# A change to a kernel

A Trainium2 kernel in raw Bass. Each change is traced through the code before it is run; then its result is given, and at the end why.

## The inputs

From the reference program:

~~~python
D_MODEL = 1024
BATCH = 1
SEQ = 256
DEPTH = 2
PLE_DIM = 256
NSA_HEADS = 8
NSA_HEAD_DIM = 64
NSA_GROUPS = 2
NSA_Q_PER_GROUP = NSA_HEADS // NSA_GROUPS
CMP_BLOCK = 32
CMP_STRIDE = 16
CMP_HIDDEN = 4 * NSA_HEAD_DIM
SLC_BLOCK = 64
N_SELECT = 16
WINDOW = 512
Q_BLOCK = 128
RET_HEADS = 4
RET_HEAD_DIM = 128
RET_CHUNK = 128
ROPE_BASE = 10000.0
D_FF = 4 * D_MODEL
EPS = 1e-6
MASK_VALUE = -1e30
FORCE_SCORE = 1e4
NSA_Q_W = NSA_HEADS * NSA_HEAD_DIM
NSA_KV_W = NSA_GROUPS * NSA_HEAD_DIM
NSA_GATE_W = 3 * NSA_HEADS
RET_W = RET_HEADS * RET_HEAD_DIM
IN_SPLITS = (NSA_Q_W, NSA_KV_W, NSA_KV_W, NSA_KV_W, NSA_KV_W, NSA_KV_W, NSA_KV_W, NSA_GATE_W,
             RET_W, RET_W, RET_W, RET_W, D_MODEL, D_MODEL)
D_IN = sum(IN_SPLITS)
HEAD_DIM = 64
MIX_WIDTH = D_MODEL
SB_WIDTH = MIX_WIDTH // 2
SB_HEADS = SB_WIDTH // HEAD_DIM
SSM_WIDTH = MIX_WIDTH - SB_WIDTH
SSM_GROUP = 16
SSM_GROUPS = SSM_WIDTH // SSM_GROUP
SSM_STATE = 64
DSA_HEADS = MIX_WIDTH // HEAD_DIM
def setup_inputs(seed=0):
    out = dict(first_inputs(seed))
    for name, value in second_inputs(seed + 1).items():
        if name != "x":
            out[name + "_2"] = value
    return out
def setup_inputs(seed=0):
    import zlib
    import numpy as np
    out = dict(_drawn_inputs(seed))
    spreads = {}
    factors = {'nsa_q_norm': 3.943,
     'nsa_k_norm': 3.636,
     'cmp_pos_k': 6.391,
     'cmp_pos_v': 2.844,
     'norm_ple': 3.099,
     'ssm_log_dt_2': 45.424,
     'ssm_lam_re_2': 64.0,
     'ssm_lam_im_2': 41.56,
     'ssm_b_re_2': 58.056,
     'ssm_b_im_2': 51.784,
     'ssm_c_re_2': 50.904,
     'ssm_c_im_2': 56.312,
     'ssm_b_glu_2': 53.031}
    for name, (base, spread) in spreads.items():
        noise = np.random.default_rng([zlib.crc32(name.encode()), seed]).standard_normal(out[name].shape)
        drawn = base * np.exp(spread * noise) if base else spread * noise
        out[name] = __import__('jax').numpy.asarray(drawn.astype(out[name].dtype))
    for name, factor in factors.items():
        out[name] = (out[name] * factor).astype(out[name].dtype)
    return out
~~~

## The kernel

This version passes the check below. Parts that the changes do not touch are left out, as marked.

~~~python
from contextlib import ExitStack
import numpy as np
import concourse.bass as bass
from concourse import mybir
F32 = mybir.dt.float32
F32R = mybir.dt.float32r
ALU = mybir.AluOpType
ACT = mybir.ActivationFunctionType
AX_X = mybir.AxisListType.X
P = 128
S = 256
TT = S // P
D = 1024
KT = D // P
DEPTH = 2
# ... lines 16 to 18 left out
SLOT = 4096
RING = 3
# ... lines 21 to 32 left out
SSM_G, SSM_C, SSM_N = 32, 16, 64
SJ = SSM_G * SSM_N // P
# ... lines 35 to 99 left out
TILES = [f"in{c}" for c in range(N_IN)] + ["up_nsa", "up_ret", "out0", "out1"] + _mlp_tiles("")
# ... lines 101 to 111 left out
TILES2 = ["sb3", "sb0", "sb1", "sb2", "sbo0", "sbo1"]
# ... lines 113 to 115 left out
SPLITS = [f"in{c}" for c in range(N_IN)] + ["up_nsa", "up_ret"] + ["out0", "out1"] + _mlp_tiles("") + ["gate0", "gate1"]
SPLITS2 = ["sbo0", "sbo1"] + _mlp_tiles("A.") + ["dso0", "dso1"] + _mlp_tiles("B.")
def _places(splits):
# ... lines 119 to 127 left out
    turn = [name for name in splits if name not in late]
    places = {name: late[name] if name in late else pairs[turn.index(name) % 2] for name in splits}
    mixed = {"sbo0": ("b4a", "b4b"), "sbo1": ("tab0", "tab1")}
    places.update((name, first[name]) for name in splits if name in first)
    places.update((name, mixed[name]) for name in splits if name in mixed)
    return places
PLACES, PLACES2 = _places(SPLITS), _places(SPLITS2)
# ... lines 135 to 137 left out
class Signal:
    def __init__(self, sem, per_layer, start=0):
        self.sem, self.per_layer, self.start = sem, per_layer, start
# ... lines 141 to 147 left out
class Steps:
    def __init__(self, where):
        self.where, self.count, self.last = where, {}, None
    def up(self, signal, by=1):
        self.count[signal] = self.count.get(signal, 0) + by
        self.last = signal
        return signal.sem
    def at(self, signal, n):
        return self.where.value(signal, n)
    def reached(self):
        return self.at(self.last, self.last.start + self.count[self.last])
    def check(self):
        bad = {s.sem.name: (n, s.per_layer) for s, n in self.count.items() if n != s.per_layer}
# ... lines 161 to 172 left out
class Kit:
    def __init__(self, mm, tp, next_tile, tile_done, turn_rows, rows_by_tile, units_by_tile, rows_by_split, mlp, finish,
                 turn_token, project, next_split, wait_split, products, tile):
        self.mm, self.tp, self.next_tile, self.tile_done = mm, tp, next_tile, tile_done
        self.turn_rows, self.rows_by_tile, self.units_by_tile = turn_rows, rows_by_tile, units_by_tile
        self.rows_by_split, self.mlp, self.finish = rows_by_split, mlp, finish
        self.turn_token, self.project = turn_token, project
# ... lines 180 to 188 left out
def program(nc, ctx, I, out):
# ... lines 190 to 195 left out
    def sig(name, per_layer=0, start=0):
        return Signal(ctx.enter_context(nc.semaphore(name)), per_layer, start)
    ring = [sb(f"ring{i}", [P, SLOT]) for i in range(RING)]
# ... lines 199 to 206 left out
    tiny = sb("tiny", [P, 512])
# ... lines 208 to 225 left out
    HALF = SLOT // 2
    w_hi = {name: digits(f"w_hi_{name}", buffer, lo, HALF)
# ... lines 228 to 250 left out
    for kind, j0, nj, place in W1_PARTS:
# ... lines 252 to 286 left out
    tile_in = [sig(f"tile_in{r}", 16 * len(TILES) // RING) for r in range(RING)]
# ... lines 288 to 290 left out
    act_step, dve_step, pool_step = sig("act_step", 62), sig("dve_step", 60), sig("pool_step", 23)
# ... lines 292 to 302 left out
    silu_ready = sig("silu_ready", 1)
    yr_sq, yr_ss, yr_rr, yr_ready = sig("yr_sq", 1), sig("yr_ss", 1), sig("yr_rr", 1), sig("yr_ready", 1)
    merge_ready = sig("merge_ready", 2)
    up_ready, up_saved = sig("up_ready", 8), sig("up_saved", 8)
# ... lines 307 to 312 stand in the diff
    ln_mv, x_turned = sig("ln_mv"), sig("x_turned")
    w_hi_ready = sig("w_hi_ready", 2 * len(SPLITS))
    pool_share = sum(name in POOL_SPLITS for name in SPLITS)
    w_lo_ready = sig("w_lo_ready", 2 * (len(SPLITS) - pool_share))
# ... lines 317 to 320 left out
    ff2_ready, ff2_saved = sig("ff2_ready", 4), sig("ff2_saved", 4)
# ... lines 322 to 330 left out
    def mlp_nth(pre):
        return 1 if pre == "B." else 0
    def w_tile(n, shape):
        k, m = shape
        return ring[n % RING][:, 0:k * m].rearrange("p (k n) -> p k n", k=k)
    block = ctx.enter_context(nc.Block())
    def pe_kit(pe, st, wide_, aux_, tiles, splits, places):
        tile = {"at": 0, "owed": 0, "st": st}
        def pay(ins):
            ins.then_inc(tile["st"].up(tile_used, tile["owed"]), tile["owed"])
            tile.update(owed=0, st=st)
        def mm(o, lhsT, rhs, start, stop, signal=None):
# ... lines 343 to 353 left out
        def next_tile(name, k, m):
            n = tile["at"]
            assert tiles[n] == name
            pe.wait_ge(tile_in[n % RING].sem, st.at(tile_in[n % RING], 16 * (n // RING + 1)))
            tile["at"] += 1
            return w_tile(n, (k, m))
        def tile_done():
            tile["owed"] += 1
# ... lines 362 to 372 left out
        def turn_token(t, half, ready, count):
            pe.wait_ge(ready.sem, st.at(ready, count))
            o = scores[:, (2 * t + half) * BANK:(2 * t + half + 1) * BANK]
            for k in range(4):
                lo = (4 * half + k) * P
                tp(o[:, k * P:(k + 1) * P], x[:, t, lo:lo + P], signal=turned if k == 3 else None)
        def project(names, pieces, saved, counts):
            w = []
            for i in range(4):
# ... lines 382 to 389 left out
                for k in range(KT):
                    last = k == KT - 1
                    if t == 0 and k % (KT // 2) == 0:
                        wait_split(names[c], k // (KT // 2))
                    if (i, k) in pieces:
# ... lines 395 to 402 stand in the diff
                pe.wait_ge(line.saved.sem, st.at(line.saved, nth))
                for j in range(k):
                    mm(b[:, 0:m], xT[:, j, t * P:(t + 1) * P], w[:, j, c0:c0 + m], j == 0, j == k - 1,
                       line.ready if j == k - 1 else None)
        def units_by_tile(line, names, w, col=0):
            for n, name in enumerate(names):
# ... lines 409 to 415 left out
        def wait_split(name, half):
            signal, n = lower_digits(name, splits)
            pe.wait_ge(signal.sem, st.at(signal, 2 * n + half + 1))
        def next_split(name, k, m):
            next_tile(name, k, m)
            halves = [w_hi[place][:, 0:k * m // 2].rearrange("p (k n) -> p k n", k=k // 2) for place in places[name]]
            lo = w_lo[(tile["at"] - 1) % RING][:, 0:k * m].rearrange("p (k n) -> p k n", k=k)
# ... lines 423 to 427 left out
        def rows_by_split(line, names, name, turned=None, counts=(0, 0), m=BANK, between=None, pieces={}):
            lo, hi = next_split(name, KT, m)
            for t, fill in enumerate(names):
# ... lines 431 to 445 left out
            tile_done()
        def mlp(pre, turns, between=None, second_token=None, between_at=3, last_turn=None):
            def ff1_by_token():
                lo, hi = next_split(f"{pre}ff1.0", KT, BANK)
                wait_split(f"{pre}ff1.0", 1)
# ... lines 451 to 461 stand in the diff
                                 wide_.ready if last else None)
                tile_done()
            def turn_hidden():
                for t in range(TT):
                    pe.wait_ge(wide_.saved.sem, st.at(wide_.saved, wide_.nth_save(f"{pre}f{t}")))
# ... lines 467 to 469 left out
            def ff1(n):
                name = f"{pre}ff1.{n}"
                lo, hi = next_split(name, KT, BANK)
                o = []
                for q in range(2):
                    b, nth = wide_.next(f"{pre}f{2 * n + q}")
# ... lines 476 to 508 left out
            def ff2(n):
                lo, hi = next_split(f"{pre}ff2.{n}", 4, D)
                wait_split(f"{pre}ff2.{n}", 1)
                pe.wait_ge(hid_lo_ready.sem, st.at(hid_lo_ready, FB // 2 * mlp_nth(pre) + 2 * n + 2))
# ... lines 513 to 535 left out
        return Kit(mm, tp, next_tile, tile_done, turn_rows, rows_by_tile, units_by_tile, rows_by_split, mlp, finish,
                   turn_token, project, next_split, wait_split, products, tile)
# ... lines 538 to 555 left out
        pe, st = head.pe, head.st
# ... lines 557 to 567 left out
    def pe_layer(pe, st, head, following):
        wide_, aux_, kit = head.wide, head.aux, head.kit
        mm, tp, next_tile, tile_done = kit.mm, kit.tp, kit.next_tile, kit.tile_done
# ... lines 571 to 767 left out
        next_split, wait_split, products = kit.next_split, kit.wait_split, kit.products
# ... lines 769 to 788 left out
        def turn(t, half):
            kit.turn_token(t, half, out_saved, 2 * t + half + 1)
# ... lines 791 to 793 left out
        def turn_fed(n):
            t, half = divmod(n, 2)
            pe.wait_ge(ff2_saved.sem, st.at(ff2_saved, 2 * t + 2))
# ... lines 797 to 805 left out
        def second_factor(t):
            if t == 0:
                pe.wait_ge(ple_in.sem, st.at(ple_in, 16))
            for c in range(2):
                n = 2 * t + c
                pe.wait_ge(ff2_saved.sem, st.at(ff2_saved, n + 1))
# ... lines 812 to 820 left out
    def act_rsqrt(st, act, dst, src, scale, eps, signal=None, power=-0.5):
        act.activation(dst, src, ACT.Ln, bias=eps_col[eps], scale=scale).then_inc(st.up(act_step), 1)
        act.wait_ge(st.last.sem, st.reached())
        act.activation(dst, dst, ACT.Exp, scale=power).then_inc(st.up(signal or act_step), 1)
# ... lines 825 to 828 left out
    def act_norm(st, act, signal=None, power=-0.5, squares=gate_t):
# ... lines 830 to 833 left out
    def act_split(st, act, tiles, splits, name, halves=(0, 1)):
        n = tiles.index(name)
        act.wait_ge(tile_in[n % RING].sem, st.at(tile_in[n % RING], 16 * (n // RING + 1)))
        places, width = PLACES if splits is SPLITS else PLACES2, split_halves(name)
        for h in halves:
            place = places[name][h]
            earlier = [tiles.index(o) for o in splits[:splits.index(name)] if place in places[o]]
            before = [TILES.index(o) - len(TILES) for o in SPLITS if place in PLACES[o]]
            n_used = (before + earlier)[-1] + 1 + RING if before + earlier else 0
            if n_used > 0:
                act.wait_ge(tile_used.sem, st.at(tile_used, n_used))
            act.activation(w_hi[place][:, 0:width], ring[n % RING][:, h * width:(h + 1) * width], ACT.Copy) \
                .then_inc(st.up(w_hi_ready), 1)
    def lower_digits(name, splits):
        mine = [n for n in splits if (n in POOL_SPLITS) == (name in POOL_SPLITS)]
        return (w_lo_pool if name in POOL_SPLITS else w_lo_ready), mine.index(name)
    def lower_split(st, eng, tiles, splits, name):
        for h in range(2):
            lower_half(st, eng, tiles, splits, name, h)
    def lower_half(st, eng, tiles, splits, name, h):
        n, nth = tiles.index(name), splits.index(name)
        signal, _ = lower_digits(name, splits)
        places, width = PLACES if splits is SPLITS else PLACES2, split_halves(name)
        c = slice(h * width, (h + 1) * width)
        eng.wait_ge(w_hi_ready.sem, st.at(w_hi_ready, 2 * nth + h + 1))
        eng.tensor_tensor(w_lo[n % RING][:, c], ring[n % RING][:, c], w_hi[places[name][h]][:, 0:width].bitcast(F32), ALU.subtract) \
            .then_inc(st.up(signal), 1)
    def hidden_pairs(name):
        kind, _, num = name.rpartition(".")
        return (2 * int(num), 2 * int(num) + 1) if kind.endswith("ff1") else ()
    def act_relu(st, act, src, at, tok, signal):
        hi, h = (v[:, at, tok] for v in (hid_hi, hid_f))
        act.activation(h, src, ACT.Relu).then_inc(st.up(signal), 1)
# ... lines 867 to 869 left out
        act.activation(hi, h, ACT.Copy).then_inc(st.up(hid_hi_ready), 1)
    def act_mlp_by_token(st, act, wide_, pre, tiles, splits):
        def save_rows(t):
# ... lines 873 to 880 stand in the diff
            act.wait_ge(hid_turned.sem, st.at(hid_turned, TT * mlp_nth(pre) + t + 1))
            act_relu(st, act, bank[2 + t].rearrange("p (f t) -> p f t", t=P), slice(0, 4), slice(t * P, (t + 1) * P), act_step)
        act_mlp(st, act, wide_, pre, tiles, splits, 1)
    def act_mlp(st, act, wide_, pre, tiles, splits, done=0):
        order = _mlp_tiles(pre)
        for here, ahead in list(zip(order, order[1:]))[done:]:
            if here != f"{pre}ff1.1" or not done:
                act_split(st, act, tiles, splits, ahead)
            for f in hidden_pairs(here):
                b, nth = wide_.next(f"{pre}f{f}")
# ... lines 891 to 897 left out
                act.activation(hi, h, ACT.Copy).then_inc(st.up(hid_hi_ready), 1)
    def dve_mlp_by_token(st, dve, pre, tiles, splits):
        lower_split(st, dve, tiles, splits, f"{pre}ff1.1")
        lower_split(st, dve, tiles, splits, f"{pre}ff2.0")
        for t in range(TT):
            hi, lo, h = (v[:, 0:4, t * P:(t + 1) * P] for v in (hid_hi, hid_lo, hid_f))
            dve.wait_ge(hid_hi_ready.sem, st.at(hid_hi_ready, FB // 2 * mlp_nth(pre) + t + 1))
            dve.tensor_tensor(lo, h, hi.bitcast(F32), ALU.subtract).then_inc(st.up(hid_lo_ready), 1)
        dve_mlp(st, dve, pre, tiles, splits, 1)
    def dve_mlp(st, dve, pre, tiles, splits, done=0):
        order = _mlp_tiles(pre)
        for here, ahead in list(zip(order, order[1:]))[done:]:
            if here != f"{pre}ff1.1" or not done:
                lower_split(st, dve, tiles, splits, ahead)
            for f in hidden_pairs(here):
                at = hid_slot(2 * f)
                hi, lo, h = (v[:, at:at + 2, :] for v in (hid_hi, hid_lo, hid_f))
                dve.wait_ge(hid_hi_ready.sem, st.at(hid_hi_ready, FB // 2 * mlp_nth(pre) + f + 1))
                dve.tensor_tensor(lo, h, hi.bitcast(F32), ALU.subtract).then_inc(st.up(hid_lo_ready), 1)
    def act_layer(act, st, following):
        wide_, aux_ = wide.again(WIDE), aux.again(AUX)
        def save_half(c, t):
# ... lines 920 to 922 left out
            act.activation(z[:, t, c * BANK:c * BANK + m], b[:, 0:m], ACT.Copy, scale=nrr[:, t:t + 1]).then_inc(st.up(wide_.saved), 1)
# ... lines 924 to 926 left out
        def exps(b):
# ... lines 928 to 931 left out
            for n in range(2 * nh):
                act.activation(e[:, n, :], view[:, n, :], ACT.Exp, bias=mx[:, n:n + 1],
                                     accum_out=sums[:, n:n + 1]) \
# ... lines 935 to 942 stand in the diff
            act.wait_ge(ple_added.sem, st.at(ple_added, 0))
            act_norm(st, act)
            act.wait_ge(st.last.sem, st.reached())
        for c in range(3):
            save_half(c, 0)
            act_split(st, act, TILES, SPLITS, f"in{c + 2}")
# ... lines 949 to 961 left out
        act_split(st, act, TILES, SPLITS, "in5")
        save_chunk(4)
        act_split(st, act, TILES, SPLITS, "in6")
# ... lines 965 to 972 left out
        for u in range(2):
            act.activation(kcd[:, u, :], kv[:, 0:DH], ACT.Copy, scale=krr).then_inc(st.up(kc_ready if u else act_step), 1)
# ... lines 975 to 1000 left out
        def save_retained(t):
            b, nth = wide_.next(f"yr{t}")
            act.wait_ge(wide_.ready.sem, st.at(wide_.ready, nth))
            act.activation(z[:, t, Z_RQ:Z_RQ + 512], b, ACT.Copy).then_inc(st.up(wide_.saved), 1)
# ... lines 1005 to 1030 left out
        for n in range(4):
# ... lines 1032 to 1034 left out
            act.activation(hi, h, ACT.Copy).then_inc(st.up(ht_high), 1)
# ... lines 1036 to 1039 left out
        act.wait_ge(ff2_saved.sem, st.at(ff2_saved, 4))
# ... lines 1041 to 1062 left out
        st, dve = head.st, head.dve
        t, half = divmod(n, 2)
# ... lines 1065 to 1078 left out
        t, half = divmod(n, 2)
# ... lines 1080 to 1085 left out
    def dve_layer(dve, st, head, following):
# ... lines 1087 to 1126 left out
        def save_probs(b, n):
            bk, nth = aux_.next(f"pt{b}.{n}")
            dve.wait_ge(aux_.ready.sem, st.at(aux_.ready, nth))
# ... lines 1130 to 1138 stand in the diff
            dve.wait_ge(cols_saved.sem, 1)
        else:
            head.turned(2)
# ... lines 1142 to 1148 left out
        for g in range(GROUPS):
            rows_ = slice(64 * g, 64 * g + 64)
            for l in range(2):
                pos = (cols if g == l else cols_turned)[rows_, C_POS:C_POS + 32].rearrange("p (k j) -> p k j", k=2)
                o = zb2[64 * l:64 * l + 64]
                for kind in range(2):
                    for jh in range(2):
                        n = NCMP - jh
                        src = bz[rows_, kind, 16 * jh:16 * jh + 16 * n].rearrange("p (n j l) -> p l j n", j=8, l=2)[:, l]
                        tt(o[:, kind, 8 * jh:8 * jh + 8, g, 0:n], src, bc(pos[:, kind, 8 * jh:8 * jh + 8], 2, n), ALU.add) \
                            .then_inc(st.up(dve_step), 1)
                tt(o[:, :, 8:16, g, NCMP - 1], bz[rows_, :, S - 1:S].broadcast_to([64, 2, 8]), pos[:, :, 8:16], ALU.add) \
# ... lines 1161 to 1303 left out
        def mix(n):
# ... lines 1305 to 1361 left out
        for n in range(4):
# ... lines 1363 to 1365 left out
            dve.scalar_tensor_tensor(out=xv, in0=scores[:, n * BANK:(n + 1) * BANK], scalar=nrr[:, t:t + 1], in1=xv,
                                     op0=ALU.mult, op1=ALU.add).then_inc(st.up(ff2_saved), 1)
# ... lines 1368 to 1414 left out
    CH = 4
# ... lines 1416 to 1425 left out
    cin = big[:, 3072:4096].rearrange("p (r i u n) -> p r i u n", r=2, i=4, u=2)
# ... lines 1427 to 1430 left out
    bin_ = big[:, 10240:10752].rearrange("p (a c) -> p a c", c=SSM_C)
# ... lines 1432 to 1444 left out
    R = [regs[:, 16 * n:16 * n + 16] for n in range(32)]
    b_col, d4 = tiny[:, 330:334], tiny[96:128, 384:400]
# ... lines 1447 to 1469 left out
     P_T2, P_DT, P_AR, P_M4, P_C, P_S, P_CN, P_SN2) = range(25)
    P_CR, P_CI, P_ABI, P_DEN = P_Y, P_W, P_SN, P_KQ
    par_in, b_in, c_in, ln_in = sig("par_in"), sig("b_in"), sig("c_in"), sig("ln_in")
# ... lines 1473 to 1483 left out
    ln_stats, ln_done = sig("ln_stats"), sig("ln_done")
# ... lines 1485 to 1506 left out
    def y_pieces(half):
        src = ge[:, half * BANK:(half + 1) * BANK].rearrange("p (q l k) -> p q l k", q=2, l=4)
        dst = yT[:, 2 * half:2 * half + 2, :].rearrange("p q (k w) -> p q k w", w=CH)
# ... lines 1510 to 1515 stand in the diff
            sp.dma_start(dst, src).then_inc(signal.sem, 16)
# ... lines 1517 to 1538 stand in the diff
            layer = "AB".find(name[0])
            if kind.endswith("ff1"):
                s, k, m = I["mlp_w1_2"][layer][:, int(num) * BANK:(int(num) + 1) * BANK], KT, BANK
            elif kind.endswith("ff2"):
                s, k, m = I["mlp_w2_2"][layer][int(num) * BANK:(int(num) + 1) * BANK, :], 4, D
            else:
                w = I[{"sb": "sb_ssm_w_in_2", "sbo": "sb_ssm_w_out_2", "ds": "dsa_w_in_2",
                       "dso": "dsa_w_out_2"}[name[:-1]]][0]
                c = int(name[-1])
                k, m = KT, min(BANK, w.shape[1] - c * BANK)
# ... lines 1549 to 1554 stand in the diff
            if name in ("A.ff1.3", "ds1", "B.ff1.3"):
                done = {"A.ff1.3": 1, "ds1": 2, "B.ff1.3": 3}[name]
                sp.wait_ge(ln_done.sem, 2 * TT * done)
                load_ln(*{1: ("ffn", 0), 2: ("mix", 1), 3: ("ffn", 1)}[done])
        for n in range(2 * TT):
            t, c = divmod(n, 2)
            col = slice(c * BANK, (c + 1) * BANK)
            sp.wait_ge(ln_done.sem, 2 * TT * 3 + n + 1)
            sp.dma_start(out[0][t * P:(t + 1) * P, col], x[:, t, col]).then_inc(stored.sem, 16)
        sp.wait_ge(stored.sem, 2 * TT * 16)
    def pe_tail(pe, st, head):
        wide_, aux_, kit = head.wide, head.aux, head.kit
        mm, tp, next_tile, tile_done = kit.mm, kit.tp, kit.next_tile, kit.tile_done
# ... lines 1568 to 1618 left out
        pe.wait_ge(aux_.saved.sem, st.at(aux_.saved, aux_.nth_save("A.x1")))
# ... lines 1620 to 1628 left out
        pe.wait_ge(c_in.sem, st.at(c_in, 64))
# ... lines 1630 to 1635 left out
        pe.wait_ge(aux_.saved.sem, st.at(aux_.saved, aux_.nth_save("A.x3")))
# ... lines 1637 to 1671 left out
        kit.units_by_tile(wide_, ["sk1"], w, 2 * P)
        tile_done()
# ... lines 1674 to 1677 left out
        w = next_tile("sb2", KT, BANK)
        kit.rows_by_tile(wide_, ["sv0"], hT, w, KT)
# ... lines 1680 to 1684 left out
        tile_done()
# ... lines 1686 to 1688 left out
        pe.wait_ge(ca_placed.sem, st.at(ca_placed, 8))
        ssm_out(0)
        pe.wait_ge(wide_.saved.sem, st.at(wide_.saved, wide_.nth_save("sv1")))
# ... lines 1692 to 1697 stand in the diff
            lo, hi = sbo[c]
            tok = slice(t * P, (t + 1) * P)
            for k in ks:
                last = k == KT - 1
                kit.products(scores[:, n * BANK:(n + 1) * BANK], ht_hi[:, k, tok], ht_lo[:, k, tok], hi(k, slice(0, BANK)),
                             lo[:, k, :], k == 0, last, proj_ready if last else None)
        kit.wait_split("sbo0", 0)
        pe.wait_ge(ao_ready.sem, st.at(ao_ready, 1))
        project_part(0, (0, 1))
        pe.wait_ge(ao_ready.sem, st.at(ao_ready, 2))
        project_part(0, (2, 3))
        kit.wait_split("sbo1", 0)
        project_part(1, range(4))
# ... lines 1711 to 1715 left out
        for half in range(2):
            pe.wait_ge(y_placed_dve.sem, st.at(y_placed_dve, 8 * (half + 1)))
            pe.wait_ge(y_placed_act.sem, st.at(y_placed_act, 8 * (half + 1)))
            for n, (b, nth) in enumerate(glu):
# ... lines 1720 to 1727 left out
        project_part(2, range(4))
        for c in range(2):
            kit.wait_split(f"sbo{c}", 1)
        pe.wait_ge(y_ready.sem, st.at(y_ready, 1))
        project_part(0, (4, 5))
        pe.wait_ge(y_ready.sem, st.at(y_ready, 2))
        project_part(0, (6, 7))
# ... lines 1735 to 1746 stand in the diff
        pe.wait_ge(wide_.saved.sem, st.at(wide_.saved, nth))
        b, nth = wide_.next("qi")
        pe.wait_ge(wide_.saved.sem, st.at(wide_.saved, nth))
        for t in range(TT):
            if t:
                turn(2, 1)
# ... lines 1753 to 1761 left out
        tile_done()
# ... lines 1763 to 1777 left out
        pe.wait_ge(ff2_saved.sem, st.at(ff2_saved, 4))
# ... lines 1779 to 1818 left out
        def weigh_values(g):
# ... lines 1820 to 1824 left out
            place = {h: n for n, h in enumerate(slots(g))}
# ... lines 1826 to 1839 left out
        def project_out(t, ks, group, between=None):
            pe.wait_ge(wide_.saved.sem, st.at(wide_.saved, wide_.nth_save(f"dt{group}")))
            tok = slice(t * P, (t + 1) * P)
            for c in range(2):
                lo, hi = dso[c]
                kit.wait_split(f"dso{c}", ks[0] // 4)
# ... lines 1846 to 1853 left out
        def query_unit(b, blk, signal=None):
# ... lines 1855 to 1902 left out
    def act_tail(act, st):
        wide_, aux_ = wide.again(WIDE2), aux.again(AUX2)
        norm = [0]
        def save(name, dst, lo=0, hi=BANK, scale=1.0, rows_=slice(0, P), last=True):
# ... lines 1907 to 1914 left out
        def high(norm, t):
            for half in range(2):
                n = 2 * t + half
                act.wait_ge(turned.sem, st.at(turned, 4 * (norm - 1) + n + 1))
# ... lines 1919 to 1921 left out
        act.wait_ge(par_in.sem, st.at(par_in, 16 * 6))
        act.activation(R[P_DT], R[P_DT], ACT.Exp).then_inc(st.up(dt_ready), 1)
        act.wait_ge(ple_added.sem, st.at(ple_added, 0))
        for v in (cd0, ca4, near.rearrange("p j w m -> p (j w) m")):
            v = flat(v)
            act.activation(v, zero_col.broadcast_to(list(v.shape)), ACT.Copy).then_inc(st.up(act_step), 1)
        act.wait_ge(sin_arg.sem, st.at(sin_arg, 1))
        act.activation(R[P_SN], R[P_RED], ACT.Sin).then_inc(st.up(act_step), 1)
        act.activation(R[P_CS], R[P_HA], ACT.Sin, bias=half_pi, scale=-1.0).then_inc(st.up(sin_ready), 1)
        act.preload_act_table_set("natural_log_exp_and_others")
        def place(dst, src, signal):
            for u in range(2):
                act.activation(dst(u), src[64 * u:64 * u + 64, :, :], ACT.Copy).then_inc(st.up(signal), 1)
# ... lines 1935 to 1937 left out
        def save_b4(first):
            for place_, n in enumerate(B4_ORDER[first:first + 4]):
                act.wait_ge(b4_turned.sem, st.at(b4_turned, first + place_ + 1))
                act.activation(part(4096 + BANK * n, BANK), bank[4 + place_], ACT.Copy).then_inc(st.up(b4_saved), 1)
# ... lines 1942 to 1959 left out
        act.activation(magtab[:, :, 1:NCH], bc(R[P_M4], 2, NCH - 1), ACT.Copy).then_inc(st.up(mag_placed), 1)
# ... lines 1961 to 1975 left out
        def softplus_parts(batch):
# ... lines 1977 to 1981 left out
            act.activation(z4, v, ACT.Copy).then_inc(st.up(act_step), 1)
# ... lines 1983 to 1989 left out
        def save_ao(batch):
            b, nth = wide_.next(f"s{'AB'[batch]}")
            act.wait_ge(wide_.ready.sem, st.at(wide_.ready, nth))
            act.activation(ht_hi[:, 2 * batch:2 * batch + 2, :].rearrange("p k t -> p (k t)"), b, ACT.Copy).then_inc(st.up(act_step), 1)
            act.activation(flat(aoT[:, 2 * batch:2 * batch + 2, :]), b, ACT.Copy).then_inc(st.up(wide_.saved), 1)
# ... lines 1995 to 2014 left out
        def y_place(half):
            act.wait_ge(aux_.saved.sem, st.at(aux_.saved, aux_.nth_save(f"y{half}")))
            for dst, src in y_pieces(half)[0:8]:
                act.activation(dst, src, ACT.Copy).then_inc(st.up(y_placed_act), 1)
# ... lines 2019 to 2026 left out
        act_split(st, act, TILES2, SPLITS2, "A.ff1.0")
        for n in range(2):
            b, nth = wide_.next(f"glu{n}")
            act.wait_ge(wide_.ready.sem, st.at(wide_.ready, nth))
            for u in range(2):
# ... lines 2032 to 2034 left out
                    act.wait_ge(y_placed_act.sem, st.at(y_placed_act, 16))
                act.activation(ge[:, blk * S:(blk + 1) * S], b[:, u * S:(u + 1) * S], ACT.Sigmoid,
                               bias=b_col[:, blk:blk + 1]) \
                    .then_inc(st.up(wide_.saved if u else act_step), 1)
# ... lines 2039 to 2044 stand in the diff
            ln_deviation(2, t)
        b, nth = wide_.next("kiw")
        act.wait_ge(wide_.ready.sem, st.at(wide_.ready, nth))
        act.activation(wiT[32:40, :], b[32:40, 0:S], ACT.Copy, scale=IDX_DIM ** -0.5 * IDX_HEADS ** -0.5) \
            .then_inc(st.up(wi_rows), 1)
        act.wait_ge(kiz_zero.sem, st.at(kiz_zero, 1))
        for hl in range(4):
            act.activation(kiz[32 * hl:32 * hl + 32, hl, :], b[0:32, 0:S], ACT.Copy) \
# ... lines 2053 to 2056 left out
        act.activation(wi, bank[2][:, 0:16], ACT.Copy).then_inc(st.up(wide_.saved), 1)
        act.activation(flat(qiT), q, ACT.Copy).then_inc(st.up(wide_.saved), 1)
# ... lines 2059 to 2068 left out
        for f in range(2):
            src = b[64 * f:64 * f + 64, :].rearrange("p (u t) -> p u t", t=S)
            for r in range(2):
                act.activation(dkT[64 * r:64 * r + 64].rearrange("p (u f) t -> p f u t", f=2)[:, f], src, ACT.Copy) \
# ... lines 2073 to 2084 left out
        def save_probs(g):
            act.wait_ge(dpt_ready.sem, st.at(dpt_ready, 2 * g + 2))
            act.activation(prob[g][:, BANK:2 * BANK], bank[3], ACT.Copy).then_inc(st.up(dpt_saved_act), 1)
        def high_out(g):
# ... lines 2089 to 2091 left out
            act.activation(hi, wide_.banks[n % 2][:, 0:DSA_GROUPS[g][2] * DH].rearrange("p (k t) -> p k t", t=P), ACT.Copy) \
# ... lines 2093 to 2095 left out
        act_split(st, act, TILES2, SPLITS2, "dso0")
# ... lines 2097 to 2101 left out
        act_split(st, act, TILES2, SPLITS2, "dso1", (0,))
# ... lines 2103 to 2105 left out
        act_split(st, act, TILES2, SPLITS2, "dso1", (1,))
# ... lines 2107 to 2115 left out
        act_split(st, act, TILES2, SPLITS2, "B.ff1.0")
        save_probs(5)
        for g in (3, 4, 5):
            high_out(g)
        wide_.at = wide_.names.index("B.f0")
# ... lines 2121 to 2126 stand in the diff
            ln_deviation(4, t)
    def dve_tail(dve, st, head):
        wide_, aux_ = wide.again(WIDE2), head.aux
# ... lines 2130 to 2137 left out
        def split_turned(names):
            for n, name in enumerate(names):
# ... lines 2140 to 2147 left out
        def add_projected(pre, t, c):
            b, nth = aux_.next(f"{pre}out{2 * t + c}")
# ... lines 2150 to 2157 left out
        def add_mlp(first, t, c):
# ... lines 2159 to 2161 left out
            stt(xv, xv, ALPHA, scores[:, n * BANK:(n + 1) * BANK], ALU.mult, ALU.add).then_inc(st.up(ff2_saved), 1)
        def layer_norm(n, add, between=None, turned_first=None):
            dve.wait_ge(ln_in.sem, st.at(ln_in, 32 * n))
            for t in range(TT):
# ... lines 2166 to 2180 left out
                for c in range(2):
                    stt(half[c], half[c], lrr[:, t:t + 1], ln_b[:, c * BANK:(c + 1) * BANK], ALU.mult, ALU.add) \
                        .then_inc(st.up(ln_done), 1)
                if t == 0 and between:
                    between()
        def low(norm, n):
            t, half = divmod(n, 2)
            hi, lo = (v[:, 4 * half:4 * half + 4, t * P:(t + 1) * P] for v in (ht_hi, ht_lo))
            dve.wait_ge(ht_high.sem, st.at(ht_high, 4 * (norm > 1) + n + 1))
# ... lines 2190 to 2209 left out
        for o, a in ((P_Y, P_LR), (P_TH, P_LI)):
            tt(R[o], R[a], R[P_DT], ALU.mult).then_inc(st.up(dve_step), 1)
# ... lines 2212 to 2240 left out
        tt(R[P_DEN], R[P_LR], R[P_LR], ALU.mult).then_inc(st.up(dve_step), 1)
        tt(R[P_T1], R[P_LI], R[P_LI], ALU.mult).then_inc(st.up(dve_step), 1)
# ... lines 2243 to 2281 left out
        dve.wait_ge(b_in.sem, st.at(b_in, 32))
# ... lines 2283 to 2380 left out
        def y_place(half):
            dve.wait_ge(aux_.saved.sem, st.at(aux_.saved, aux_.nth_save(f"y{half}")))
            for dst, src in y_pieces(half)[8:16]:
                copy(dst, src).then_inc(st.up(y_placed_dve), 1)
# ... lines 2385 to 2517 left out
    def pool_tail(pool, st):
        pool.wait_ge(hid_hi_ready.sem, (DEPTH - 1) * hid_hi_ready.per_layer + 1)
# ... lines 2520 to 2524 left out
        for name in ("dso0", "dso1"):
            lower_split(st, pool, TILES2, SPLITS2, name)
    def small_loads(i):
        def vec(name):
            return I[name][i:i + 1]
        small = [(vec_rows[8 * n:8 * n + 8, :], vec(v).rearrange("o (k p) -> (o k) p", p=P))
                 for n, v in enumerate(("norm_mix", "norm_mlp", "norm_ple"))]
# ... lines 2532 to 2534 left out
        for n, v in enumerate(("cmp_pos_k", "cmp_pos_v")):
            small.append((vec_rows[C_POS + 16 * n:C_POS + 16 * n + 16, :],
                          I[v][i].rearrange("(j l) d -> j (l d)", l=2)))
        for n, v in enumerate(("cmp_w2_k", "cmp_w2_v")):
            small.append((w2[:, n], I[v][i].rearrange("(h p) d -> p h d", p=P)))
        return small
    @block.sync
    def _(sp):
        sp.dma_start(x[:, :, :], I["x"][0].rearrange("(t p) n -> p t n", p=P)).then_inc(x_in.sem, 16)
        for i in range(DEPTH):
            where = Where(i)
            def src(name):
                return I[name][i]
            if i:
                sp.wait_ge(small_used.sem, i * small_used.per_layer + 1)
            small = small_loads(i)
            if i:
                for n, (dst, s) in enumerate(small[:9]):
                    sp.dma_start(dst, s).then_inc((small_in if n else mix_in).sem, 16)
# ... lines 2554 to 2560 stand in the diff
                                     s.rearrange("(j p) n -> p j n", p=P)).then_inc(w1_in.sem, 16)
                    for dst, s in small[9:]:
                        sp.dma_start(dst, s).then_inc(late_in.sem, 16)
                    sp.dma_start(p_sb[:, :, :], I["p"][i].rearrange("b s n -> (b s) n")
                                 .rearrange("(t p) n -> p t n", p=P)).then_inc(late_in.sem, 16)
                sp.wait_ge(tile_used.sem, where.value(tile_used, n + 1))
                if name == "ff1.3":
                    sp.dma_start(w_ple, src("w_ple").rearrange("(k p) n -> p k n", p=P)).then_inc(ple_in.sem, 16)
                kind, _, num = name.partition(".")
                if name.startswith("in"):
                    c = int(name[2:])
                    m = min(BANK, D_IN - c * BANK)
                    s, k = src("w_in")[:, c * BANK:c * BANK + m], KT
                elif name in ("up_nsa", "up_ret"):
                    s, k, m = src("w_" + name), 4, D
                elif kind == "ff1":
                    s, k, m = src("w_ff1")[:, int(num) * BANK:(int(num) + 1) * BANK], KT, BANK
                elif kind == "ff2":
                    s, k, m = src("w_ff2")[int(num) * BANK:(int(num) + 1) * BANK, :], 4, D
                else:
# ... lines 2581 to 2588 stand in the diff
        pe.sem_inc(tile_used.sem, RING)
        pe.wait_ge(ident_in.sem, 16)
        pe.wait_ge(x_in.sem, 16)
        steps = [Steps(Where(i)) for i in range(DEPTH)] + [Steps(Where())]
        heads = [layer_head(pe, st) for st in steps[:DEPTH]] + [tail_head(pe, steps[DEPTH])]
        for i in range(DEPTH):
            pe_layer(pe, steps[i], heads[i], heads[i + 1])
        pe_tail(pe, steps[DEPTH], heads[DEPTH])
        for st in steps[:DEPTH]:
            st.check()
    @block.scalar
    def _(act):
        act.sem_inc(wide.saved.sem, 2)
        act.dma_start(ident, I["const"][:, 0:P]).then_inc(ident_in.sem, 16)
        act.wait_ge(small_used.sem, 1)
        for n, (dst, s) in enumerate(small_loads(0)[:9]):
            act.dma_start(dst, s).then_inc((small_in if n else mix_in).sem, 16)
        act.wait_ge(eps_set.sem, 4)
        act.wait_ge(x_in.sem, 16)
        steps = [Steps(Where(i)) for i in range(DEPTH)] + [None]
        for i in range(DEPTH):
# ... lines 2610 to 2626 left out
        for st in steps[:DEPTH]:
# ... lines 2628 to 2642 left out
def kernel(**inputs):
# ... lines 2644 to 2648 left out
    I = {name[3:]: nc.dram_tensor(name, a.shape, mybir.dt.from_np(a.dtype), kind="ExternalInput").ap()
# ... lines 2650 to 2653 left out
~~~

## The check

Each version is built for the chip and then run in the instruction-level simulator with its race detector on. The run must end, and the outputs must be finite and agree with the reference within bounds. A version can fail by a data race, a semaphore race, a deadlock, NaN or inf, wrong values, a read of memory that it has not written, or a refusal by the build. The simulator fills memory that was never written with NaN and refuses most reads of bytes that still belong to an earlier tile. The race detector takes semaphore waits and drains, with what follows from them, as order. Queue order serves between TensorE's matmuls and transposes, except in the row-tile case below; on another engine it does not order a compute instruction's write after an earlier compute instruction's read, whatever the distance. It also counts as data races, when nothing orders them, two engines on one PSUM bank and 32-partition quadrant, reads included; two matmuls from different row tiles of one tiling mode into one bank and quadrant; and two Pool instructions in which different Q7 cores both read or both write the same 16 partitions, the cores being counted from each operand's start partition. A wait on an engine's compute instruction covers its earlier compute instructions. Most reads of SBUF or PSUM bytes last written under another tensor's name are refused, padding included.

## Change 1, to the kernel above

~~~diff
--- before.py
+++ after.py
@@ -307,6 +307,7 @@
     out_ready, out_saved = sig("out_ready", 4), sig("out_saved", 4)
     ple_ready, ple_added = sig("ple_ready", 4), sig("ple_added", 4)
     x_high = sig("x_high", 4)
+    first_half_in = sig("first_half_in")
     mix_in, cols_ready, cols_saved = sig("mix_in", 16), sig("cols_ready"), sig("cols_saved")
     ht_split, ht_high = sig("ht_split", 12), sig("ht_high", 4)
     turned, gained = sig("turned", 4), sig("gained", 4)
@@ -395,8 +396,8 @@
                         pieces[i, k]()
                     products(b, ht_hi[:, k, tok], ht_lo[:, k, tok], hi(k, slice(0, BANK)), lo[:, k, :], k == 0, last,
                              out_ready if last else None)
-            tile_done()
-            tile_done()
+                if t == 1:
+                    tile_done()
         def rows_by_tile(line, names, xT, w, k, c0=0, m=BANK):
             for t, name in enumerate(names):
                 b, nth = line.next(name)
@@ -451,11 +452,11 @@
                 for t in range(TT):
                     b, nth = wide_.next(f"{pre}f{t}")
                     pe.wait_ge(wide_.saved.sem, st.at(wide_.saved, nth))
-                    if t:
-                        second_token()
                     tok = slice(t * P, (t + 1) * P)
                     for k in range(KT):
                         last = k == KT - 1
+                        if t == 0 and k == KT - 2:
+                            second_token()
                         if k % (KT // 2) == 0:
                             pe.wait_ge(ht_split.sem, st.at(ht_split, turns + 2 * t + k // (KT // 2) + 1))
                         products(b, ht_hi[:, k, tok], ht_lo[:, k, tok], hi(k, slice(0, BANK)), lo[:, k, :], k == 0, last,
@@ -873,8 +874,8 @@
             b, nth = wide_.next(f"{pre}f{t}")
             act.wait_ge(wide_.ready.sem, st.at(wide_.ready, nth))
             act.activation(hid_rows[t], b, ACT.Copy).then_inc(st.up(wide_.saved), 1)
+        act_split(st, act, tiles, splits, f"{pre}ff1.1", (1,))
         save_rows(0)
-        act_split(st, act, tiles, splits, f"{pre}ff1.1")
         save_rows(1)
         act_split(st, act, tiles, splits, f"{pre}ff2.0")
         for t in range(TT):
@@ -935,8 +936,11 @@
                     .then_inc(st.up(exp_ready if n == 2 * nh - 1 else act_step), 1)
         act.preload_act_table_set("natural_log_exp_and_others")
         if st.where.layer == 0:
+            act.wait_ge(first_half_in.sem, 16)
+            act.activation(w_hi[PLACES["in0"][0]][:, 0:HALF], ring[0][:, 0:HALF], ACT.Copy).then_inc(st.up(w_hi_ready), 1)
+            act_split(st, act, TILES, SPLITS, "in0", (1,))
             act_norm(st, act)
-            act_split(st, act, TILES, SPLITS, "in0")
+            act.wait_ge(st.last.sem, st.reached())
             act_split(st, act, TILES, SPLITS, "in1")
         else:
             act_split(st, act, TILES, SPLITS, "in1")
@@ -1130,9 +1134,9 @@
             copy(ptb[b][:, 4 * n:4 * n + 4, :].rearrange("p b t -> p (b t)"), bk).then_inc(st.up(aux_.saved), 1)
         if st.where.layer == 0:
             head.first_token()
+            lower_half(st, dve, TILES, SPLITS, "in0", 0)
             head.turned(2)
-            for h in range(2):
-                lower_half(st, dve, TILES, SPLITS, "in0", h)
+            lower_half(st, dve, TILES, SPLITS, "in0", 1)
             head.turned(3)
             dve.wait_ge(cols_ready.sem, 1)
             copy(cols[:, 8:64], scores[:, 8:64]).then_inc(cols_saved.sem, 1)
@@ -1510,6 +1514,33 @@
         return [(dst[32 * jl:32 * jl + 32, :, :, w], src[32 * w:32 * w + 32, :, jl, :]) for w in range(CH) for jl in range(4)]
     def flat(ap):
         return ap.rearrange("p a b -> p (a b)")
+    def load_parameters(sp, tile_):
+        def load(dst, src, signal):
+            sp.dma_start(dst, src).then_inc(signal.sem, 16)
+        def scattered(dst, src, signal):
+            sp.dma_start(dst, src, allow_slow_non_contiguous=True).then_inc(signal.sem, 16)
+        if tile_ == "ff1.4":
+            scattered(R[P_LR], I["ssm_lam_re_2"][0].rearrange("(j u) n -> (u n) j", u=2), par_in)
+        elif tile_ == "ff2.3":
+            scattered(R[P_LI], I["ssm_lam_im_2"][0].rearrange("(j u) n -> (u n) j", u=2), par_in)
+        elif tile_ == "ff1.5":
+            for u in range(2):
+                scattered(R[P_DT][64 * u:64 * u + 64, :],
+                          I["ssm_log_dt_2"][0].rearrange("(j u) -> u j", u=2)[u:u + 1, :].broadcast_to([64, SJ]), par_in)
+        elif tile_ == "ff2.4":
+            scattered(d4, I["ssm_d_2"][0].rearrange("(j u) c -> (u c) j", u=2), par_in)
+        elif tile_ == "ff1.6":
+            scattered(b_col, I["ssm_b_glu_2"][0].rearrange("(r p) -> p r", r=4), par_in)
+        elif tile_ == "ff2.5":
+            load(bin_[:, 0:SJ, :], I["ssm_b_re_2"][0].rearrange("(j u) n c -> (u n) j c", u=2), b_in)
+        elif tile_ == "ff1.7":
+            load(bin_[:, SJ:2 * SJ, :], I["ssm_b_im_2"][0].rearrange("(j u) n c -> (u n) j c", u=2), b_in)
+        elif tile_ == "ff2.6":
+            for u in range(2):
+                load(cin[:, 0, :, u, :], I["ssm_c_re_2"][0].rearrange("(i g) c n -> (g c) i n", i=4), c_in)
+        elif tile_ == "ff2.7":
+            for u in range(2):
+                load(cin[:, 1, :, u, :], I["ssm_c_im_2"][0].rearrange("(i g) c n -> (g c) i n", i=4), c_in)
     def sp_tail(sp):
         where = Where()
         def load(dst, src, signal):
@@ -1517,22 +1548,6 @@
         def load_ln(which, n):
             for dst, v in ((ln_g, "g"), (ln_b, "b")):
                 load(dst, I[f"ln_{which}_{v}_2"][n:n + 1, :].broadcast_to([P, D]), ln_in)
-        def scattered(dst, src, signal):
-            sp.dma_start(dst, src, allow_slow_non_contiguous=True).then_inc(signal.sem, 16)
-        for r, name in ((P_LR, "ssm_lam_re_2"), (P_LI, "ssm_lam_im_2")):
-            scattered(R[r], I[name][0].rearrange("(j u) n -> (u n) j", u=2), par_in)
-        for u in range(2):
-            scattered(R[P_DT][64 * u:64 * u + 64, :],
-                 I["ssm_log_dt_2"][0].rearrange("(j u) -> u j", u=2)[u:u + 1, :].broadcast_to([64, SJ]), par_in)
-        scattered(d4, I["ssm_d_2"][0].rearrange("(j u) c -> (u c) j", u=2), par_in)
-        scattered(b_col, I["ssm_b_glu_2"][0].rearrange("(r p) -> p r", r=4), par_in)
-        for r, name in enumerate(("ssm_b_re_2", "ssm_b_im_2")):
-            load(bin_[:, SJ * r:SJ * (r + 1), :], I[name][0].rearrange("(j u) n c -> (u n) j c", u=2), b_in)
-        for r, name in enumerate(("ssm_c_re_2", "ssm_c_im_2")):
-            for u in range(2):
-                load(cin[:, r, :, u, :], I[name][0].rearrange("(i g) c n -> (g c) i n", i=4), c_in)
-        sp.wait_ge(ff2_saved.sem, DEPTH * ff2_saved.per_layer)
-        load_ln("mix", 0)
         for n, name in enumerate(TILES2):
             sp.wait_ge(tile_used.sem, where.value(tile_used, n + 1))
             kind, _, num = name.rpartition(".")
@@ -1549,6 +1564,8 @@
                 s = w[:, c * BANK:c * BANK + m]
             sp.dma_start(w_tile(n, (k, m)), s.rearrange("(k p) n -> p k n", p=P)) \
                 .then_inc(tile_in[n % RING].sem, 16)
+            if name == "sb2":
+                load_ln("mix", 0)
             if name == "A.ff1.0":
                 sp.wait_ge(sw_ready.sem, where.value(sw_ready, 1))
                 sp.dma_start(w_glu, I["ssm_w_glu_2"][0].rearrange("(k p) n -> p k n", p=P)).then_inc(glu_in.sem, 16)
@@ -1692,6 +1709,9 @@
         sb_values(0)
         ssm_out(1)
         sb_values(1)
+        def turn(norm, t):
+            for half in range(2):
+                kit.turn_token(t, half, ln_done, 4 * (norm - 1) + 2 * t + half + 1)
         sbo = [kit.next_split(f"sbo{c}", KT, BANK) for c in range(2)]
         def project_part(n, ks):
             t, c = divmod(n, 2)
@@ -1735,12 +1755,10 @@
         project_part(1, range(4, 8))
         project_part(2, range(4, 8))
         tile_done()
-        project_part(3, range(8))
+        project_part(3, range(6))
+        turn(1, 0)
+        project_part(3, (6, 7))
         tile_done()
-        def turn(norm, t):
-            for half in range(2):
-                kit.turn_token(t, half, ln_done, 4 * (norm - 1) + 2 * t + half + 1)
-        turn(1, 0)
         kit.mlp("A.", 0, lambda: turn(2, 0), lambda: turn(1, 1))
         w = next_tile("ds3", KT, DSA_IN - I_QI)
         kiw, nth = wide_.next("kiw")
@@ -2039,6 +2057,8 @@
         act.preload_act_table_set("natural_log_exp_and_others")
         for t in range(TT):
             ln_deviation(1, t)
+            if t:
+                act_split(st, act, TILES2, SPLITS2, "A.ff1.1", (0,))
             high(1, t)
         act_mlp_by_token(st, act, wide_, "A.", TILES2, SPLITS2)
         for t in range(TT):
@@ -2121,6 +2141,8 @@
         st.count[wide_.saved] += 2 * len(DSA_GROUPS)
         for t in range(TT):
             ln_deviation(3, t)
+            if t:
+                act_split(st, act, TILES2, SPLITS2, "B.ff1.1", (0,))
             high(3, t)
         act_mlp_by_token(st, act, wide_, "B.", TILES2, SPLITS2)
         for t in range(TT):
@@ -2554,7 +2576,7 @@
             for n, name in enumerate(TILES):
                 if n == RING and i == 0:
                     sp.dma_start(const[:, P:CONST_W], I["const"][:, P:CONST_W]).then_inc(const_in.sem, 16)
-                if n == RING + 1:
+                if n == RING + 2:
                     for kind, j0, nj, place in W1_PARTS:
                         s = src("cmp_w1_" + "kv"[kind])[j0 * P:(j0 + nj) * P, :]
                         sp.dma_start(place.rearrange("p (j n) -> p j n", n=CMP_HID),
@@ -2581,8 +2603,13 @@
                     c = int(name[-1])
                     s = src("w_out" if name.startswith("out") else "w_ple_gate")[:, c * BANK:(c + 1) * BANK]
                     k, m = KT, BANK
-                sp.dma_start(w_tile(n, (k, m)), s.rearrange("(k p) n -> p k n", p=P)) \
-                    .then_inc(tile_in[n % RING].sem, 16)
+                place, s = w_tile(n, (k, m)), s.rearrange("(k p) n -> p k n", p=P)
+                if n == i == 0:
+                    sp.dma_start(place[:, 0:KT // 2], s[:, 0:KT // 2]).then_inc(first_half_in.sem, 16)
+                    place, s = place[:, KT // 2:KT], s[:, KT // 2:KT]
+                sp.dma_start(place, s).then_inc(tile_in[n % RING].sem, 16)
+                if i == DEPTH - 1:
+                    load_parameters(sp, name)
         sp_tail(sp)
     @block.tensor
     def _(pe):
~~~

### Trace

1. Inventory, in diff order.
- New semaphore `first_half_in`.
- `project`: the two trailing `tile_done()` calls become one per t==1 part.
- `ff1_by_token`: `second_token()` moves into t=0 at k=6.
- `act_mlp_by_token`: ff1.1 half 1 only, ahead of `save_rows(0)`.
- `act_layer`, layer 0: in0 is split half by half, ahead of `act_norm`, and a wait is added.
- `dve_layer`: the in0 half 0 subtraction moves ahead of `head.turned(2)`.
- `load_parameters` replaces loads at the start of `sp_tail`. It writes R, d4, b_col, bin_ and cin, and raises par_in, b_in and c_in.
- `load_ln("mix", 0)` moves after tile sb2, and the ff2_saved wait is dropped.
- `turn` is defined earlier, and `turn(1, 0)` sits inside project part 3.
- ACT tail: half 0 of A.ff1.1 and B.ff1.1 is split before `high(.., 1)`.
- The cmp_w1 loads move from n=4 to n=5.
- The first tile is loaded by two DMAs.

2. First tile, split load. `place[:, 0:KT // 2]` is 4×512 = 2048 columns of ring0, and `HALF = SLOT // 2` = 2048, so the ranges agree. First half: first_half_in reaches 16. Second half: tile_in[0] reaches 16, the same count as before. ACT waits for 16 on `first_half_in` and writes the place's half 0 with w_hi_ready=1. `act_split(..., (1,))` then waits for tile_in[0] at 16 and gives w_hi_ready=2. The skill page on DMA says only the full 16 means landed, and each semaphore carries one DMA here. Is the skipped tile_used wait needed? In layer 0 the `before` indices are negative, so n_used is at most 3, which `pe.sem_inc(tile_used.sem, RING)` gives with no earlier reader. Nothing is lost.

3. DVE side. `lower_half(..., "in0", 0)` waits for w_hi_ready 1, half 1 waits for 2. ACT's half 0 followed first_half_in, so ring0's first 2048 columns are ordered for DVE through ACT. PE takes `wait_split` per half. Can DVE block? ACT's in0 work waits only on DMAs here, so `head.turned(2)` is delayed, not held. Lines 1065 to 1085 are left out; the printed ones show no return edge.

4. `act_norm` now follows the in0 split. Formerly the in0 hand-off placed the norm before PE's result; now `save_half` reading `nrr` needs another order. The added `act.wait_ge(st.last.sem, st.reached())` supplies it before in1, as the other branch does. Could gate_t, the squares scratch, overlay in0's place? In layer 1 no in0 split stands beside `act_norm`; only in1 follows, so in0's digits there appear to be held already while the norm runs. The printed lines give no overlay.

5. `project`. Where t==1, each part ends with one `tile_done()`. There are two such parts, c=0 and c=1, so the total stays 2. The first is owed after out0's second token and paid on a matmul of the next part. The tensor engine page says matmuls complete in program order, so that increment follows all out0 reads. The next ring load is released earlier, correctly.

6. `second_token` at k=6 of token 0. Its transposes go to `scores` banks 2 and 3 while f0's group is open in a wide bank. Could that bank be one of them? The former code wrote these banks after taking f1's wide bank, and ff2 sums in scores while ff1 uses wide; the allocation itself is not printed. The zero region is one bank, so a separate bank is unharmed. Waits: ht_split 1 at k=0 and 2 at k=4, then ln_done 3 and 4 for A. ln_done 3 needs project part 3, `ln_deviation(1, 1)` and DVE's layer norm, none of which needs f0's result. The old order also had ht_split 2 before ln_done 3. No cycle.

7. `turn(1, 0)` between k=5 and k=6 of part 3. It waits for ln_done 1 and 2, which come from token 0, whose parts 0 and 1 finished earlier in `project_part(1, range(4, 8))`. It writes banks 0 and 1 while bank 3 is open. DVE's reads of banks 0 and 1 precede ln_done. `turned` goes up in the same order. Part 3's last product still signals `proj_ready` at k=7. `turn` is now defined before its first use.

8. ACT's early A.ff1.1 half 0, at t=1 after `ln_deviation(1, 1)`. Assuming A.ff1.1 directly follows A.ff1.0, indices are sbo0=4, sbo1=5, A.ff1.0=6, A.ff1.1=7. Tile 7 waits for tile 4's release, owed after part 2 and paid by part 3's matmuls, which precede token 1's norm. So tile_in arrives without ACT's `high(1, 1)`. The w_hi_ready sequence remains half 0 then half 1, and `act_mlp` still skips the tile when `done`. Two ups in all.

9. B.ff1.1. Its ring slot or place may depend on dso0/dso1 being released, and that payment may sit on f0's first matmul. Does f0's k=0 need ACT at t=1? It needs ht_split for token 0, fed by `high(3, 0)`, and B.ff1.0's split, both earlier on ACT. It can issue; ACT is released; PE then stops at k=6 for ln_done of token 1, for which `ln_deviation` has already run. The chain ends.

10. `load_parameters` counts. par_in: LR, LI, DT twice, d4, b_col = 6, matching `16 * 6`. b_in: 2, matching 32. c_in: 4, matching 64. The names ff1.4 to ff1.7 and ff2.3 to ff2.7 lie in eight pairs. It runs only at i == 1. Each waiter wants the full count.

11. Earlier writes: do R, tiny[330:334], tiny[96:128, 384:400], big[3072:4096] or big[10240:10752] hold live layer data during layer 1's MLP? Each load follows `tile_used` for its tile, so attention and output projection reads on PE, and what fed them, are past. Hidden digits or gate scratch overlaying `big` would race; the allocations are left out, and no printed line shows one.

12. `load_ln("mix", 0)`. Removed wait: ff2_saved at DEPTH×4. sb2 is tile 3 and waits for sb3's release. sb3 multiplies the final x, which follows ff2_saved and the PLE addition, so the new point is later. `layer_norm` waits on `32 * n`, and the two loads give 32. The next `load_ln` waits on ln_done, so counts do not mix.

13. cmp_w1 at n=5 comes after the tile_used wait for n=4, later than before. Its earlier readers are further past; its consumers wait on w1_in, and tile 1's release does not need the compression.

14. Weighing. Counts, half boundaries and PE/ACT waits close. The riskiest new access is the DMA into `big` and `tiny` during layer 1's MLP; the line in front of it is `sp.wait_ge(tile_used.sem, where.value(tile_used, n + 1))`, with overlays unseen. A race there is the main remaining possibility; a pass is the forecast.

Verdict before the run: it passes the check (chance of passing: 71 in 100).

### Result

The version passed the check.

## Why change 1 passed

A near version failed with a data race:

~~~text
RaceCondition: Single-core race (core 0)
READ(tiny) without proper synchronization with prior op WRITE(tiny) which is Activation instruction #16, but this READ is only synchronized with Activation instructions through #15.
Prior Instruction I-8989 : ACT Activation wait:S[act_step]>=3 out=[dt.float32@tiny_set+170:[[512, 128], [1, 2]]] in=[dt.float32@tiny_set+170:[[512, 128], [1, 2]], 0, -0.5, 0] func=ActivationFunctionType.Exp  update:S[act_step]++1
[cut]
~~~

From that version to this one:

~~~diff
--- before.py
+++ after.py
@@ -941,4 +941,5 @@
             act_split(st, act, TILES, SPLITS, "in0", (1,))
             act_norm(st, act)
+            act.wait_ge(st.last.sem, st.reached())
             act_split(st, act, TILES, SPLITS, "in1")
         else:
~~~

The place most easily broken is the reordering in layer 0 of `act_layer`. Before the change, `act_norm(st, act)` came first and `act_split(st, act, TILES, SPLITS, "in0")` followed. Those two later increments of `w_hi_ready`, on which PE's in0 products rest, stood between the norm's last write and `save_half`, whose `scale=nrr[:, t:t + 1]` reads the norm's result from SBUF. The wait on PE's result therefore likely covered the norm too, since a wait on an engine's compute instruction covers its earlier compute instructions.

The change puts both in0 splits in front of the norm, so that cover goes. The added `act.wait_ge(st.last.sem, st.reached())` replaces it: `st.last` is the signal of the norm's final increment.

The near version lacks only this line. Its message names the write: ACT I-8989, an `Exp` with scale -0.5 over two columns of `tiny`, which fits `act_rsqrt`'s second activation with `power=-0.5`. The read is synchronized only through Activation #15 while the write is #16. The reading instruction is cut from the message; likely it is `save_half`'s activation reading `nrr`. The rule comes from the check's statement and the message: queue order on ScalarE is not taken as order. The vector-engine page also reports a stale ScalarE statistic read as the next op's `scale`.

On a chip. No chip run of this version is shown, and a pass in the simulator leaves that open.

The trace in hindsight. The forecast was right, and step 4 decided it: it names `save_half` reading `nrr`, the hand-off lost by moving in0, and the added wait that supplies the order.

One clause of step 4 is false. It says that in layer 1 "only in1 follows" the norm, and that the added wait stands before in1 "as the other branch does". The printed `else:` branch runs `act_split(st, act, TILES, SPLITS, "in1")` first, and then `act_norm(st, act)` and its wait. The step's inference that in0's digits are already held while that norm runs does not suffer from this. 

Step 14 ranked the loads into `big` and `tiny` as riskiest; the near version's race lay instead at step 4's line. Steps 4 (overlay of `gate_t`), 6 (the wide bank), 9 (a place tied to dso0 or dso1) and 11 (live data under the new loads) rested on left-out lines, and step 8 on an assumed tile order. The pass settles these doubts for the simulator only.

To carry over. When a ScalarE norm is moved behind work whose later hand-off used to cover its result, check that a wait that covers the norm's last instruction, or an explicit drain, stands before the same engine reads that result as a scale.
